# A change to a kernel

A Trainium2 kernel in raw Bass. Each change is traced through the code before it is run; then its result is given, and at the end why.

## The inputs

From the reference program:

~~~python
D_MODEL = 1024
BATCH = 1
SEQ = 1024
DEPTH = 1
MEM_LEN = 256
EXPAND = 2
D_MIX = EXPAND * D_MODEL
GLA_HEADS = 4
GLA_HEAD_K = 128
GLA_HEAD_V = 256
GLA_KEY_WIDTH = GLA_HEADS * GLA_HEAD_K
GLA_VAL_WIDTH = GLA_HEADS * GLA_HEAD_V
GLA_LOWRANK = 16
GLA_GATE_TAU = 16.0
HGRN_HEADS = 4
HGRN_HEAD_DIM = 128
HGRN_WIDTH = HGRN_HEADS * HGRN_HEAD_DIM
LB_FLOOR = 1e-30
XATTN_HEADS = 4
XATTN_HEAD_DIM = 128
XATTN_WIDTH = XATTN_HEADS * XATTN_HEAD_DIM
SPLIT_SIZES = (GLA_KEY_WIDTH, GLA_KEY_WIDTH, GLA_VAL_WIDTH, GLA_LOWRANK,
               HGRN_WIDTH, HGRN_WIDTH, HGRN_WIDTH,
               XATTN_WIDTH,
               D_MIX)
D_IN_PROJ = 6160
CHUNK = 16
NORM_EPS = 1e-6
GRID_W = 64
CTX_LEN = 256
N_MIXERS = 2
N_CONV_LAYERS = (DEPTH + N_MIXERS - 1) // N_MIXERS
N_DELTA_LAYERS = DEPTH // N_MIXERS
CONV_WIDTH = 31
DN_HEADS = 8
DN_HEAD_DIM = D_MODEL // DN_HEADS
DN_SHORT_CONV = 5
DN_CHUNK = 64
N_DIRS = 2
DN_QKV = 3 * D_MODEL
FFN_HIDDEN = 4 * D_MODEL
EPS = 1e-6
def setup_inputs(seed=0):
    out = dict(first_inputs(seed))
    for name, value in second_inputs(seed + 1).items():
        if name != "x":
            out[name + "_2"] = value
    return out
def setup_inputs(seed=0):
    import zlib
    import numpy as np
    out = dict(_drawn_inputs(seed))
    spreads = {}
    factors = {'gla_b_gate': 3.319,
     'norm1_g_2': 8.0,
     'norm2_g_2': 17.492,
     'final_g_2': 19.491,
     'conv_b_pw1_2': 8.0,
     'conv_b_dw_2': 8.0,
     'conv_ln_g_2': 23.051,
     'conv_ln_b_2': 23.63,
     'conv_b_pw2_2': 40.894}
    for name, (base, spread) in spreads.items():
        noise = np.random.default_rng([zlib.crc32(name.encode()), seed]).standard_normal(out[name].shape)
        drawn = base * np.exp(spread * noise) if base else spread * noise
        out[name] = __import__('jax').numpy.asarray(drawn.astype(out[name].dtype))
    for name, factor in factors.items():
        out[name] = (out[name] * factor).astype(out[name].dtype)
    return out
~~~

## The kernel

This version passes the check below. Parts that the changes do not touch are left out, as marked.

~~~python
from contextlib import ExitStack
import numpy as np
import concourse.bass as bass
from concourse import mybir
F32 = mybir.dt.float32
F32R = mybir.dt.float32r
U8 = mybir.dt.uint8
ALU = mybir.AluOpType
ACT = mybir.ActivationFunctionType
AXX = mybir.AxisListType.X
T = 1024
D = 1024
NT = T // 128
KT = D // 128
EPS = 1e-6
SCALE = 128.0 ** -0.5
# ... lines 17 to 24 left out
HG = 8
NW = 4
RATE = [0.9, 1.1, 2.0, 1.5, 0.85]
# ... lines 28 to 33 stand in the diff
VOFF, _o = {}, 0
for _n, _c in VECS:
    VOFF[_n] = _o
# ... lines 37 to 46 stand in the diff
        plan += [("hi", p, 0), ("hi", p, 1)]
    plan += [("xq", h) for h in range(4)]
    plan += [("gate", e) for e in range(5)]
# ... lines 50 to 76 left out
class Queue:
# ... lines 78 to 87 left out
    def dma(self, chan, fn, *waits):
        ws = list(flat(waits))
        for w in ws:
            if isinstance(w, Op):
                w.needed = True
        op = Op(self, fn, ws)
        chan.count += 16
        self.ops.append((op, chan.sem))
        return Dma(chan.sem, chan.count)
    def number(self):
        n = 0
        for op, sem in self.ops:
            if sem is None and op.needed:
                n += 1
            op.count = n
    def emit(self, eng):
        seen = {}
        for op, dsem in self.ops:
            for w in op.waits:
                sem = w.sem if isinstance(w, Dma) else w.q.sem
                if seen.get(id(sem), 0) < w.count:
# ... lines 109 to 111 left out
            if dsem is not None:
# ... lines 113 to 118 left out
class Ring:
    def __init__(self, items):
        self.items, self.n, self.free = items, 0, [None] * len(items)
    def take(self):
        i = self.n % len(self.items)
        self.n += 1
        return i, self.items[i], self.free[i]
def build_program(nc, wall, wmod, xT, memT, vecs, gup, ident_d, masks_d, out, oscr):
    es = ExitStack()
    with es:
# ... lines 129 to 131 left out
        def at(name, cols, dt, off):
            assert off + cols * size[dt] <= END, (name, off + cols * size[dt] - END)
            return nc.alloc_sbuf_tensor_at(name, [128, cols], dt, offset=off)
        def take(name, cols, dt=F32):
            o = base[0]
            base[0] += (cols * size[dt] + 31) // 32 * 32
            return at(name, cols, dt, o)
        hb0 = base[0]
# ... lines 140 to 143 left out
        RAW = at("RAW", NW * 1024, F32, wl0)
# ... lines 145 to 151 left out
        RES = take("RES", 8 * T)
        x0 = base[0]
        K4 = 4096
        BANKS = [es.enter_context(nc.psum_tensor(f"B{i}", [128, 512], F32))[:, :] for i in range(8)]
        def sem(name):
            return es.enter_context(nc.semaphore(name))
        PE, AC, DV, PO, SP = (Queue(sem(f"s_{n}")) for n in ("pe", "act", "dve", "pool", "sp"))
        G, S, O = Ring(BANKS[0:3]), Ring(BANKS[3:6]), Ring(BANKS[6:8])
        def chan(name):
            return Chan(sem(name))
        def vcol(name, i=0):
            o = VOFF[name] + i
            return vec[:, o:o + 1]
# ... lines 165 to 167 left out
        def copy(o, i, *w, scale=None):
            if scale is None:
                return AC(lambda e: e.activation(o, i, ACT.Copy), *w)
            return AC(lambda e: e.activation(o, i, ACT.Copy, scale=scale), *w)
        def act(o, i, f, *w, **kw):
            return AC(lambda e: e.activation(o, i, f, **kw), *w)
        def tt(o, a, b, op, *w, q=None):
            return (q or DV)(lambda e: e.tensor_tensor(o, a, b, op), *w)
        def ts(o, a, s1, s2, op0, op1, *w, q=None):
            if s2 is None:
                return (q or DV)(lambda e: e.tensor_scalar(o, a, s1, None, op0), *w)
            return (q or DV)(lambda e: e.tensor_scalar(o, a, s1, s2, op0, op1), *w)
        def stt(o, a, s, b, op0, op1, *w):
            return DV(lambda e: e.scalar_tensor_tensor(out=o, in0=a, scalar=s, in1=b, op0=op0, op1=op1), *w)
        def mm(o, l, r, st, sp, *w, skip=False):
            return PE(lambda e: e.matmul(o, l, r, start=st, stop=sp, skip_group_check=skip), *w)
# ... lines 184 to 186 left out
        t_vec = SP.dma(chan("d_vec"), lambda e: e.dma_start(vec[:, :], vecs))
        t_ones = PO(lambda e: e.memset(ones[:, :], 1.0))
        mhalf = small[:, 0:8]
        t_mh = PO(lambda e: e.memset(mhalf, -0.5))
# ... lines 191 to 196 stand in the diff
            while len(load_tok) <= q:
# ... lines 198 to 206 stand in the diff
            while len(split_tok) < min(n_units, j + 3, len(load_tok)):
                u_split()
        def u_load():
            q = len(load_tok)
            raw = RAW[:, q % NW * 1024:q % NW * 1024 + 1024]
            load_tok[q] = SP.dma(raw_ch[q % NW], lambda e: e.dma_start(raw, wall[q, :, :]), done_tok.get(q - NW))
        def u_get(*kind):
            j = at_unit[0]
            assert UNITS[j] == kind, (UNITS[j], kind)
            at_unit[0] += 1
            u_advance(j)
            return (j,) + split_tok[j]
        def u_done(j, tok):
            done_tok[j] = tok
            u_advance(at_unit[0] - 1)
        bg, bg2 = [], []
        credit = [0.0]
        rate = [0.5]
        turn = [0]
        def tick(us):
            credit[0] += rate[0] * us
            while credit[0] >= 1.0 and (bg or bg2):
                credit[0] -= 1.0
# ... lines 230 to 235 stand in the diff
            step_in(lane)
        def step_in(lane):
            try:
                next(lane[0])
            except StopIteration:
                lane.pop(0)
        def drain(upto=0):
            while len(bg) > upto:
                step()
            while bg2 and not upto:
                step_in(bg2)
        PASS = 0.2133
        def gemm(outs, w, wt, rhs, rt, nk):
            hi, lo, th, tl = w
            toks = {}
            for k in range(nk):
                for n, (a, b, ta) in enumerate(((hi, 0, th), (hi, 1, th), (lo, 0, tl))):
                    for h, ps, free in outs:
                        toks[h] = mm(ps, wt(a, k), rhs(b, k, h), k == 0 and n == 0, k == nk - 1 and n == 2,
                                     ta, rt(b, k, h), free)
                tick(3 * PASS * len(outs))
            return toks
        def unit_k(a, k):
            return a[:, k * 128:(k + 1) * 128]
        hbt = {}
        def hb(part, k, h=None):
            o = part * 8 * T + k * T
            return HB[:, o:o + T] if h is None else HB[:, o + h * 512:o + h * 512 + 512]
# ... lines 264 to 274 left out
        def project(kind, evac, before=None):
            j, *w = u_get(*kind)
            held = []
            for h in range(2):
                i, bank, free = G.take()
                tok = gemm([(h, bank, free)], w, unit_k, hb, hb_tok, 8)[h]
                if before is None:
                    G.free[i] = evac(h, bank, tok)
                else:
                    held.append((h, bank, tok, i))
            u_done(j, tok)
            if before is not None:
                before()
                for h, bank, tok, i in held:
                    G.free[i] = evac(h, bank, tok)
            return tok
        def cut(x, h):
            return x[:, h * 512:(h + 1) * 512]
# ... lines 293 to 323 left out
        def sums(acc, tacc, tiles=range(NT), into=None, first=True, last=True):
            i, bank, free = into or S.take()
            for t in tiles:
                tok = mm(bank[:, t:t + 1], acc[:, t * 128:(t + 1) * 128], ones[:, 0:1],
                         first and (into is None or t == tiles[0]), last, tacc, t_ones, free, skip=True)
            return i, bank[:, tiles[0]:tiles[-1] + 1], tok
        def inv_root(o, i, div, *w):
            n = o.shape[1]
            a = ts(o, i, 1.0 / div, EPS, ALU.mult, ALU.add, *w)
            return a, PO(lambda e: e.tensor_tensor(o, o, mhalf[:, 0:n], ALU.pow), a, t_mh)
        def spread(r, tr_, dg, take, *w):
            n = r.shape[1]
            td = tt(dg.rearrange("p (c n) -> p c n", c=n), ident[:, :].unsqueeze(1).to_broadcast([128, n, 128]),
                    r.unsqueeze(2).to_broadcast([128, n, 128]), ALU.mult, tr_, t_ident, *w)
            i, ps, free = take()
            for h in range(n // 4):
                tok = mm(ps[:, h * 512:h * 512 + 512], ones[:, :], dg[:, h * 512:h * 512 + 512], True, True,
                         td, t_ones, free)
            return i, ps, tok
# ... lines 343 to 359 stand in the diff
            t_x[k] = SP.dma(x_ch[k], lambda e: e.dma_start(xr[k], xT[:, k, :]))
# ... lines 361 to 399 stand in the diff
                tok = mm(ob[:, :], ones[:, :], dg0[:, h * 512:h * 512 + 512], True, True, td, t_ones, free)
                t_R[0] = S.free[oi] = copy(R[:, h * 512:h * 512 + 512], ob[:, :], tok)
        for l in range(7):
            t_mask = DV(lambda e, l=l: e.tensor_copy(masks[:, l * 256:(l + 1) * 256].rearrange("p (c n) -> p c n", c=4),
                                                     mst[:, l * 64:(l + 1) * 64].unsqueeze(1).to_broadcast([128, 4, 64])),
                        t_mst)
        mt = [None] * 8
        def mem_norm():
# ... lines 408 to 433 left out
            for k in range(8):
# ... lines 435 to 437 left out
                th = copy(h_, mtm[:, :], t1)
                tl = tt(l_, mtm[:, :], h_.bitcast(F32), ALU.subtract, th)
                mt[k] = (th, tl)
            S.free[si] = tl
        o = x0 + K4
# ... lines 443 to 449 stand in the diff
        MK = at("MK", 1024, F32, o + 4 * K4)
        MV = at("MV", 1024, F32, o + 5 * K4)
        PP = at("PP", 768, F32, o + 6 * K4)
        PT = at("PT", 512, F32, o + 6 * K4 + 3072)
# ... lines 454 to 460 stand in the diff
        got = [G.take(), G.take(), G.take(), O.take()]
        toks = gemm_units([w0, w0, w1, w1], [(n % 2, bank, free) for n, (i, bank, free) in enumerate(got)],
# ... lines 463 to 507 stand in the diff
        SS = small[:, 32:40]
        RS = small[:, 40:48]
        fin_n = [0, 0]
        def finish(hh, dv, nw, e0, t_ss, t_o):
            cs = slice(4 * hh, 4 * hh + 4)
            a, tr_ = inv_root(RS[:, cs], SS[:, cs], dv, t_ss, st["SS"][hh])
# ... lines 514 to 546 left out
        def linear(s, tq, tk, tg, vb, v0, dv, tv, nw, e0, freed):
# ... lines 548 to 566 left out
            for l in range(7):
                H = 1 << l
# ... lines 569 to 598 left out
            for c in range(8):
# ... lines 600 to 614 left out
                oi, ob, free = O.take()
                tp = mm(ob[:, 0:dv], ch(AB, c), vc, True, c == 0, t_a[hh], tv, free)
                if c:
                    tp = mm(ob[:, 0:dv], ch(q, c), s_old, False, True, t_s, t_q[hh])
                    st["ST"][(c - 1) % 3] = [tp, t_n if c < 7 else None]
                if c < 7:
# ... lines 621 to 630 stand in the diff
                yield
            st["KT"], st["T"] = tkv, [[t_t, t_n]] * 2
            freed(tp)
        def cross(h, s, tq):
# ... lines 635 to 643 left out
                t1 = DV(lambda e: e.tensor_reduce(nm, bank[:, 0:256], AXX, ALU.max), tp, st["SS"])
# ... lines 645 to 662 left out
            def values_of(t, t_o):
                pt, tpt, t3, se = got[t]
                oi, ob, free = O.take()
                for m in range(2):
                    tp = mm(ob[:, 0:128], pt[:, m * 128:(m + 1) * 128], MV[:, m * 512 + h * 128:m * 512 + h * 128 + 128],
                            m == 0, m == 1, tpt, t_mv, free)
# ... lines 669 to 677 stand in the diff
                if t >= 2:
                    if t in (2, 6):
                        osb_ready((t - 2) // 4)
                        t_o = []
                    t_ss = values_of(t - 2, t_o)
# ... lines 683 to 693 left out
        def values(name, i, vslot):
            ja, *wa = u_get(name, i, 0)
            jb, *wb = u_get(name, i, 1)
            vb = VB[vslot]
            for hf in range(4):
                gi, ps, free = G.take()
                for tl_ in range(2):
                    t = 2 * hf + tl_
                    for k in range(8):
                        hi, lo, th, tl = wa if k < 4 else wb
                        for n, (a, b, tb) in enumerate(((0, hi, th), (1, hi, th), (0, lo, tl))):
                            tok = mm(ps[:, tl_ * 256:(tl_ + 1) * 256], hb(a, k)[:, t * 128:(t + 1) * 128],
                                     b[:, (k % 4) * 256:(k % 4 + 1) * 256], k == 0 and n == 0, k == 7 and n == 2,
                                     tb, hbt[k, 0][a], free)
                        tick(3 * PASS / 2)
                if hf == 3:
                    u_done(ja, tok)
                    u_done(jb, tok)
                for tl_ in range(2):
                    t = 2 * hf + tl_
                    tv = copy(vb[:, t * 256:(t + 1) * 256], ps[:, tl_ * 256:(tl_ + 1) * 256], tok, v_free[vslot], t_R,
# ... lines 715 to 720 stand in the diff
            s = nset % 2
            nset += 1
            q, k, g = sets[s]
            def q_out(hf, bank, tok):
                return stt(cut(q, hf), bank, SCALE, cut(R, hf), ALU.mult, ALU.mult, tok, set_free[s], t_R)
            def k_out(hf, bank, tok):
                return tt(cut(k, hf), bank, cut(R, hf), ALU.mult, tok, set_free[s], t_R)
            tqs, tks, ups = [None] * 2, [None] * 2, []
            def keep(into, f):
                def evac(hf, bank, tok):
                    into[hf] = f(hf, bank, tok)
# ... lines 732 to 738 stand in the diff
            for hf in range(2):
                gi, ps, free = G.take()
                tok = mm(ps, gupt[0:16, h * 128:(h + 1) * 128], GLR[0:16, hf * 512:(hf + 1) * 512], True, True,
                         t_glr, t_gup, free)
                t1 = act(cut(g, hf), ps, ACT.Abs, tok, set_free[s], bias=b)
                t2 = ts(ps, ps, b, 0.0, ALU.add, ALU.min, tok, t1)
                ups.append((gi, ps, t1, t2))
            t1 = act(g[:, :], g[:, :], ACT.Exp, ups[0][2], t1, scale=-1.0)
            t1 = act(g[:, :], g[:, :], ACT.Ln, t1, bias=1.0)
# ... lines 748 to 755 stand in the diff
            bg.append(linear(s, tqs, tks, tg, VB[h % 2], 0, 256, tv, lambda f: vcol("gla_nw", f), 2 * h, freed))
        lbw = small[:, 64:80]
# ... lines 758 to 761 left out
        t2 = DV(lambda e: e.reciprocal(pr, ex), t1)
        t2 = tt(pr, pr, ex, ALU.mult, t2)
        t2 = tt(ex, pr, pr, ALU.subtract, t2)
        t_fl = ts(fl, ex, FLOOR, None, ALU.max, None, t2)
        t_om = ts(om, ex, -1.0, 1.0, ALU.mult, ALU.add, t2)
        rate[0] = RATE[1]
        for pr_ in range(2):
            got = []
            for i in range(2):
# ... lines 771 to 780 left out
                project(("hq", h), h_out(q, tqs), lambda: drain(1 if i == 0 else 0))
# ... lines 782 to 797 left out
        rate[0] = RATE[2]
        for h in range(4):
# ... lines 800 to 805 left out
            project(("xq", h), xq_out, lambda: drain(1))
# ... lines 807 to 809 left out
        p2_done = [st["A"], st["KT"], st["T"], v_free, t_glr]
        tail = [None]
        xo = x0 + K4
        NM_ = 5
        GA = [at(f"GA{i}", 1024, F32, xo + i * K4) for i in range(2)]
        OI = [at(f"OI{i}", 1024, F32, xo + (2 + i) * K4) for i in range(2)]
        MX = [(at(f"MXH{i}", 1024, F32R, xo + (4 + 2 * i) * K4), at(f"MXL{i}", 1024, F32R, xo + (5 + 2 * i) * K4))
              for i in range(NM_)]
        MACC = [at(f"MACC{i}", 512, F32, xo + 14 * K4 + i * 2048) for i in range(2)]
        MRAW = at("MODRAW", 1536, F32, xo + 14 * K4 + 4096)
        ga_free, oi_free = [p2_done] * 2, [p2_done] * 2
        mx_free = [p2_done] * 2 + [None] * 3
        oi_ch = [chan("d_oi0"), chan("d_oi1")]
        mx_tok = {}
        def after_cross():
            drain()
# ... lines 826 to 836 stand in the diff
                i, bank, free = ring.take()
                tok = gemm([(h, bank, free)], w, unit_k, hb, hb_tok, 8)[h]
                t1 = ring.free[i] = tt(cut(ga, h), bank, cut(R, h), ALU.mult, tok, ga_free[s], t_R)
# ... lines 840 to 851 stand in the diff
        sc = small[:, 24:32]
        mod_ch = [chan(f"d_mod{i}") for i in range(3)]
# ... lines 854 to 889 left out
        x_tok = [None] * 8
        res = [RES[:, f * T:(f + 1) * T] for f in range(8)]
# ... lines 892 to 900 stand in the diff
            cs = slice(h * 512, (h + 1) * 512)
            if t_acc[h] is None:
                t_acc[h] = act(acc[:, cs], rh(f, h), ACT.Square, *w, **kw)
# ... lines 904 to 919 left out
        def wo_evac(g):
            def evac(f, h, bank, tok):
                t = rt_[f, h] = tt(rh(f, h), rh(f, h), bank, ALU.add, tok, rt_[f, h])
                if g == NG - 1:
                    add_sq(ACC1, f, h, sta, t, ga_free, oi_free)
                    add_sq(ACC2, f, h, stb, t, ga_free, oi_free, scale=vcol("fin_w", f))
                return t
# ... lines 927 to 941 stand in the diff
        B.free = G.free + S.free
        S = O
        R1, R2, RR, W1 = small[:, 80:88], small[:, 88:96], small[:, 96:104], small[:, 104:112]
# ... lines 945 to 949 left out
        def hs(x, h):
            return x[:, 4 * h:4 * h + 4]
# ... lines 952 to 961 left out
        def between_blocks(h):
# ... lines 963 to 968 left out
            t2 = tt(hs(R2, h), hs(RR, h), ss2, ALU.mult, t1, tp2)
            S.free[si] = t2
            _, tr2 = inv_root(hs(R2, h), hs(R2, h), D, t2)
            t_rr = tt(hs(RR, h), hs(R1, h), hs(R2, h), ALU.mult, tr2, t2)
            for _ in range(WAIT[1]):
# ... lines 974 to 979 stand in the diff
        t_r1 = [None] * 2
        for g in range(NG):
# ... lines 982 to 1002 left out
        drain()
        p4 = [None]
        xo = x0
# ... lines 1006 to 1011 left out
        UPH, UPL = at("UPH", UPW, F32R, hb0), at("UPL", UPW, F32R, hb0 + UPW * 4)
# ... lines 1013 to 1041 left out
        def conv_pool(f, ui, up, tu):
            co = seg(CO[f])
            t = act(co, tap(up, 0), ACT.Identity, tu, p4, scale=wcol(f, 0), bias=vcol("b_dw", f))
            for k in range(1, TAPS):
                i = k % 2
                tp_ = act(seg(PR[i]), tap(up, k), ACT.Copy, tu, conv_state["pool"][i], scale=wcol(f, k))
# ... lines 1048 to 1054 stand in the diff
            w = vcols("w_dw", 8 * TAPS)[:, f * TAPS:(f + 1) * TAPS]
            tw = copy(WTH[:, 0:TAPS], w, t_vec, free_hb)
            twl = tt(WTL[:, 0:TAPS], w, WTH[:, 0:TAPS].bitcast(F32), ALU.subtract, tw)
# ... lines 1058 to 1064 left out
            for k in range(TAPS):
# ... lines 1066 to 1068 left out
                for n, (d, u, td) in enumerate(((dh, UPH, tdh), (dh, UPL, tdh), (dl, UPH, tdl))):
                    for h in range(2):
                        tok = mm(got[h][1], d[:, :], tap(u, k)[:, h * 8:(h + 1) * 8, :], k == 0 and n == 0,
                                 k == TAPS - 1 and n == 2, td, tu[h], got[h][2])
                dfree[k % 4] = tok
                tick(6 * PASS)
# ... lines 1075 to 1094 stand in the diff
        rate[0] = 1.0
        got = [u_get("pa", 0), u_get("pg", 0), u_get("pa", 1)]
        banks = {}
        bg.append(between_blocks(1))
        for h in range(2):
            if h == 1:
                drain()
# ... lines 1102 to 1106 left out
                    u_done(j, toks[n])
        p4[0] = [rt_[7, 0], rt_[7, 1], hbt[7, 0], hbt[7, 1], tm_free, sqn["free"], sta, stb, t_r1]
        conv_state.update(sg=p4, dve=p4, pool=[p4, p4])
# ... lines 1110 to 1116 stand in the diff
            for h in range(2):
                i, bank, free = B.take()
                out_.append((i, bank, gemm([(h, bank, free)], w, unit_k, hb, hb_tok, 8)[h]))
            u_done(j, out_[1][2])
            return out_
        for f in range(8):
# ... lines 1123 to 1126 left out
            for h in range(2):
                (ai, ab, atok), (gi, gb, gtok) = a_b[h], g_b[h]
                t1 = B.free[gi] = act(cut(SG, h), gb, ACT.Sigmoid, gtok, conv_state["sg"], bias=vcol("b_pw1", 8 + f))
                tu = B.free[ai] = stt(seg(up)[:, 8 * h:8 * h + 8, PAD:PAD + SEG], ab.rearrange("p (s t) -> p s t", s=8),
                                      vcol("b_pw1", f), seg(SG)[:, 8 * h:8 * h + 8, :], ALU.add, ALU.mult,
                                      atok, t1, ufree)
# ... lines 1133 to 1148 stand in the diff
            ln["mu"] = B.free[into[0]] = ts(M6, into[1][:, 0:8], 1.0 / (6 * 128), None, ALU.mult, None, tp)
        def shift_rows():
            ln["m6b"] = []
            for h in range(2):
                i, Rb, tR = spread(hs(M6, h), ln["mu"], cut(DG6, h), B.take, last_pw1)
                B.free[i] = copy(cut(M6B, h), Rb, tR, last_pw1)
                ln["m6b"].append(B.free[i])
        def squares(f, t_y, h=None):
# ... lines 1157 to 1161 left out
            for t in [4 * hh + n for hh in ws for n in range(4)]:
                ln["v"] = tp = mm(vsum[1][:, t:t + 1], YT[i][:, t * 128:(t + 1) * 128], ones[:, 0:1],
                                  f == 0 and t == 0, f == 7, q, vsum[2], skip=True)
# ... lines 1165 to 1175 stand in the diff
        done = [[], []]
        for f in (6, 7):
            for h in range(2):
# ... lines 1179 to 1194 left out
        c_all = list(co_tok)
        lo_ = xo + 8 * K4
# ... lines 1197 to 1204 stand in the diff
        t2 = tt(RV, RV, D2, ALU.subtract, t1, t2)
        t_rv = PO(lambda e: e.tensor_tensor(RV, RV, mhalf, ALU.pow), t2, t_mh)
# ... lines 1207 to 1211 left out
        for h in range(2):
            (ri, Rb, tR), (di, Db, tD) = sp[h]
            for f in range(8):
# ... lines 1215 to 1218 left out
                t2 = tt(ch_, ch_, Db, ALU.subtract, tD, t1)
                t3 = act(z[:, :], ch_, ACT.Silu, t2, zf[i], scale=vcol("ln_g", f), bias=vcol("ln_b", f))
                th = copy(hb(0, f, h), z[:, :], t3, hb_free[0])
                tl = tt(hb(1, f, h), z[:, :], hb(0, f, h).bitcast(F32), ALU.subtract, th, hb_free[0], q=PO)
# ... lines 1223 to 1233 stand in the diff
        ACC3 = at("ACC3", 1024, F32, xo)
        sqn["buf"], sqn["free"], sqn["n"] = [at(f"SQ3{i}", 512, F32, xo + K4 + i * 2048) for i in range(4)], [p5] * 4, 0
# ... lines 1236 to 1249 left out
        ta = ts(A2, modcol[:, 32:40], 1.0, None, ALU.add, None, t_mod[8], t_mod[9])
# ... lines 1251 to 1253 left out
        def before_mlp(h):
            for _ in range(WAIT[0]):
                yield
            si, ss, tp = sums(ACC3, st3[h], range(4 * h, 4 * h + 4))
            S.free[si], tr_ = inv_root(hs(R3, h), ss, D, tp)
            for _ in range(WAIT[2]):
# ... lines 1260 to 1265 stand in the diff
        mlp_in = [None, None]
        def plain(f):
            return [(f, unit_k)]
        rate[0] = 1.0
        tok = by_halves([(("pw2", f), plain(f)) for f in range(3)], hb, hb_tok, 8, pw2_evac, outer=True)
# ... lines 1271 to 1277 left out
        tok = by_halves([(("pw2", f), plain(f)) for f in (5, 6, 7)], hb, hb_tok, 8, pw2_evac, first_half_done)
        drain()
        hb_free[0] = tok
        NH = 2 * GT
        HID = [(at(f"HIDH{i}", 1024, F32R, xo + (2 * i) * K4), at(f"HIDL{i}", 1024, F32R, xo + (2 * i + 1) * K4))
               for i in range(NH)]
        RL = at("RL", 512, F32, xo + 2 * NH * K4)
# ... lines 1285 to 1332 left out
        got = [u_get("w1", i) for i in range(3)]
        held = []
        for h in range(2):
            if h == 1:
                drain()
# ... lines 1338 to 1350 left out
        for g in range(HG):
# ... lines 1352 to 1357 left out
            else:
# ... lines 1359 to 1363 left out
                drain()
                bg.append(last_norm(1))
                drain()
# ... lines 1367 to 1388 left out
def lay_out(inputs):
# ... lines 1390 to 1392 left out
    w1, w2 = f["mlp_w1_2"][0], f["mlp_w2_2"][0]
    OFF = {}
    at = 0
# ... lines 1396 to 1439 left out
    xT = f["x"][0].T.reshape(8, 128, T).transpose(1, 0, 2)
# ... lines 1441 to 1443 left out
    for l in range(7):
        H = 1 << l
# ... lines 1446 to 1458 left out
    oscr = nc.dram_tensor("oscr", (16, 128, T), F32, kind="Internal").ap()
# ... lines 1460 to 1462 left out
~~~

## The check

Each version is built for the chip and then run in the instruction-level simulator with its race detector on. The run must end, and the outputs must be finite and agree with the reference within bounds. A version can fail by a data race, a semaphore race, a deadlock, NaN or inf, wrong values, a read of memory that it has not written, or a refusal by the build. The simulator fills memory that was never written with NaN and refuses most reads of bytes that still belong to an earlier tile.

## Change 1, to the kernel above

~~~diff
--- before.py
+++ after.py
@@ -28,6 +28,7 @@
 WAIT = [3, 9, 3]
 CONV = ["dve", "pool", "dve", "dve", "pool", "dve", "dve", "pe"]
 LN_AT = 14
+AHEAD = 2.5
 VECS = [("norm_w", 8), ("b_gate", 4), ("gla_nw", 2), ("lb", 4), ("hgrn_nw", 1), ("mem_nw", 8), ("x_nw", 1),
         ("fin_w", 8), ("c", 8), ("b_mod", 48), ("n1", 8), ("n2", 8), ("fin_g", 8), ("b_pw1", 16),
         ("w_dw", 8 * TAPS), ("b_dw", 8), ("ln_g", 8), ("ln_b", 8), ("b_pw2", 8)]
@@ -37,10 +38,11 @@
     _o += _c
 NV = _o
 def unit_plan():
-    plan = [("glr",), ("gq", 0)] + [("mk", i) for i in range(4)] + [("mv", i) for i in range(4)]
+    plan = [("glr",)]
     for h in range(4):
-        plan += [("gq", h)] if h else []
-        plan += [("gk", h), ("gv", h, 0), ("gv", h, 1)]
+        plan += [("gq", h), ("gk", h), ("gv", h, 0), ("gv", h, 1)]
+        if h == 0:
+            plan += [("mk", i) for i in range(4)] + [("mv", i) for i in range(4)]
     for p in range(2):
         for h in (2 * p, 2 * p + 1):
             plan += [("hq", h), ("hf", h)]
@@ -191,6 +193,7 @@
         raw_ch = [chan(f"d_raw{i}") for i in range(NW)]
         n_units = len(UNITS)
         load_tok, split_tok, done_tok = {}, {}, {}
+        hi_by = [AC]
         at_unit = [0]
         def u_split():
             q = len(split_tok)
@@ -198,9 +201,13 @@
                 u_load()
             s = slice(q % NW * 1024, q % NW * 1024 + 1024)
             raw, hi, lo = RAW[:, s], WH[:, s], WL[:, s]
-            th = copy(hi, raw, load_tok[q], done_tok.get(q - NW))
+            if hi_by[0] is AC:
+                th = copy(hi, raw, load_tok[q], done_tok.get(q - NW))
+            else:
+                th = ts(hi, raw, 1.0, 0.0, ALU.mult, ALU.add, load_tok[q], done_tok.get(q - NW), q=PO)
             tl = tt(lo, raw, hi.bitcast(F32), ALU.subtract, load_tok[q], th, q=PO)
             split_tok[q] = (hi, lo, th, tl)
+            now["pool"] += 2.3
         def u_advance(j):
             while len(load_tok) < min(n_units, j + NW) and (len(load_tok) < NW or len(load_tok) - NW in done_tok):
                 u_load()
@@ -230,6 +237,23 @@
                 step()
             if not (bg or bg2):
                 credit[0] = min(credit[0], 1.0)
+            now["pe"] += us
+            for lane in lanes:
+                while lanes[lane] and now[lane] < now["pe"] + AHEAD:
+                    lane_step(lane)
+        lanes = {"dve": [], "pool": []}
+        now = {"pe": 0.0, "dve": 0.0, "pool": 0.0}
+        COST = {"dve": 1.2, "pool": 2.35}
+        def lane_add(lane, work):
+            if not lanes[lane]:
+                now[lane] = max(now[lane], now["pe"])
+            lanes[lane].append(work)
+        def lane_step(lane):
+            now[lane] += COST[lane]
+            step_in(lanes[lane])
+        def lanes_step():
+            lane = min((x for x in lanes if lanes[x]), key=lambda x: now[x])
+            lane_step(lane)
         def step():
             turn[0] += 1
             lane = bg2 if (bg2 and turn[0] % 2) or not bg else bg
@@ -343,17 +367,15 @@
         xr = [RES[:, k * T:(k + 1) * T] for k in range(8)]
         o = x0
         R = at("R", 1024, F32, o)
-        sq = [at(f"p0sq{i}", 1024, F32, o + (1 + i) * K4) for i in range(2)]
-        acc0 = at("p0acc", 1024, F32, o + 3 * K4)
+        sq = [at(f"p0sq{i}", 1024, F32, o + i * K4) for i in (1, 2, 4, 5)]
+        acc0, acc1 = at("p0acc0", 1024, F32, o + 3 * K4), at("p0acc1", 1024, F32, o + 6 * K4)
         dg0 = at("p0dg", 1024, F32, o + 4 * K4)
-        mraw = at("mraw", 8 * 256, F32, o + 6 * K4)
-        mem_end = o + 6 * K4 + 3 * 8192
-        mhi = at("mhi", 8 * 256, F32R, o + 6 * K4 + 8192)
-        mlo = at("mlo", 8 * 256, F32R, o + 6 * K4 + 16384)
-        macc = at("macc0", 256, F32, mem_end)
-        msq = at("msq", 256, F32, mem_end + 1024)
-        mdg = at("mdg", 256, F32, mem_end + 2048)
-        mtm = at("mtm", 256, F32, mem_end + 3072)
+        macc, msq, mdg, mtm = (at(f"mem{i}", 256, F32, o + 8 * K4 + i * 1024) for i in range(4))
+        mraw = at("mraw", 8 * 256, F32, o + 9 * K4)
+        mhi = at("mhi", 8 * 256, F32R, o + 11 * K4)
+        mlo = at("mlo", 8 * 256, F32R, o + 15 * K4)
+        mst = at("mst", 448, F32, o + 17 * K4)
+        gupt = at("gupt", 512, F32, o + 17 * K4 + 2048)
         x_ch = [chan(f"d_x{k}") for k in range(8)]
         t_x = [None] * 8
         def load_x(k):
@@ -361,39 +383,48 @@
         load_x(0)
         u_load()
         load_x(1)
+        load_x(2)
         u_load()
-        for k in range(2, 8):
+        for k in range(3, 8):
             load_x(k)
         t_mem = SP.dma(chan("d_mem"), lambda e: e.dma_start(mraw[:, :], memT))
         u_load()
-        mst = at("mst", 448, F32, x0 + 13 * K4)
         t_mst = SP.dma(chan("d_mask"), lambda e: e.dma_start(mst[:, :], masks_d))
-        gupt = at("gupt", 512, F32, x0 + 67 * 1024 - 2048)
         t_gup = SP.dma(chan("d_gup"), lambda e: e.dma_start(gupt[0:16, :], gup))
-        sqf = [None, None]
+        u_load()
+        sqf, ta = [None] * 4, [None, None]
         for k in range(8):
-            th = copy(hb(0, k), xr[k], t_x[k], t_vec, scale=vcol("norm_w", k))
-            tl = stt(hb(1, k), xr[k], vcol("norm_w", k), hb(0, k).bitcast(F32), ALU.mult, ALU.subtract, th)
+            w = vcol("norm_w", k)
+            if k % 2:
+                th = ts(hb(0, k), xr[k], w, 0.0, ALU.mult, ALU.add, t_x[k], t_vec, q=PO)
+            else:
+                th = copy(hb(0, k), xr[k], t_x[k], t_vec, scale=w)
+            tl = stt(hb(1, k), xr[k], w, hb(0, k).bitcast(F32), ALU.mult, ALU.subtract, th)
             hbt[k, 0] = hbt[k, 1] = (th, tl)
+            if k in (0, 2):
+                u_split()
+            a, q = k % 2, (DV, PO)[k % 2]
+            acc = (acc0, acc1)[a]
             if k < 2:
-                u_split()
-            if k == 0:
-                ta = act(acc0[:, :], xr[0], ACT.Square, t_x[0])
+                ta[a] = act(acc[:, :], xr[k], ACT.Square, t_x[k])
                 continue
-            q = act(sq[k % 2][:, :], xr[k], ACT.Square, t_x[k], sqf[k % 2])
-            ta = tt(acc0[:, :], acc0[:, :], sq[k % 2][:, :], ALU.add, q, ta)
-            sqf[k % 2] = ta
-        last_x = [hbt[7, 0], ta]
+            i = 2 * a + k // 2 % 2
+            t = act(sq[i][:, :], xr[k], ACT.Square, t_x[k], sqf[i])
+            ta[a] = sqf[i] = tt(acc[:, :], acc[:, :], sq[i][:, :], ALU.add, t, ta[a], q=q)
+        hi_by[0] = PO
+        last_x = [hbt[6, 0], hbt[7, 0], ta]
         xr_r = small[:, 16:24]
         t_R = [None]
         def x_stats():
-            si, ss, tp = sums(acc0, ta)
-            S.free[si], tr_ = inv_root(xr_r, ss, D, tp)
-            yield
-            yield
-            yield
+            into = S.take()
+            sums(acc0, ta[0], range(8), into, True, False)
+            i, ss, tp = sums(acc1, ta[1], range(8), into, False, True)
+            S.free[i], tr_ = inv_root(xr_r, ss, D, tp)
+            for _ in range(4):
+                yield
             td = tt(dg0[:, :].rearrange("p (c n) -> p c n", c=8), ident[:, :].unsqueeze(1).to_broadcast([128, 8, 128]),
                     xr_r.unsqueeze(2).to_broadcast([128, 8, 128]), ALU.mult, tr_, t_ident)
+            yield
             yield
             for h in range(2):
                 oi, ob, free = S.take()
@@ -443,7 +474,8 @@
         KT_ = at("KT", 1024, F32, o + 0 * K4)
         VB = [at(f"VB{i}", 2048, F32, o + (1 + 2 * i) * K4) for i in range(2)]
         ST = at("ST", 768, F32, o + 5 * K4)
-        GLR = at("GLR", 1024, F32, o + 5 * K4 + 3072)
+        GLR = at("GLR", 1024, F32, o + 6 * K4)
+        DUMP = at("DUMP", 256, F32, o + 7 * K4)
         o = x0 + 36 * 1024
         OSB = at("OSB", 2048, F32, o)
         OT = [at(f"OT{i}", 512, F32, o + 8192 + i * 2048) for i in range(4)]
@@ -454,7 +486,7 @@
         sets = [[at(f"set{i}{n}", 1024, F32, res0 + (3 * i + a) * K4) for a, n in enumerate("qkg")] for i in range(2)]
         TB = at("TB", 1024, F32, res0 + 6 * K4)
         AB = at("AB", 1024, F32, res0 + 7 * K4)
-        bg2 += [x_stats(), mem_norm()]
+        S = Ring(BANKS[3:5])
         rate[0] = 0.8
         j0, *w0 = u_get("glr")
         j1, *w1 = u_get("gq", 0)
@@ -463,45 +495,30 @@
                           unit_k, hb, hb_tok, 8)
         u_done(j0, toks[1])
         u_done(j1, toks[3])
-        drain()
-        tq0 = [None] * 2
+        bg2 += [x_stats(), mem_norm()]
+        step()
+        j2, *w2 = u_get("gk", 0)
+        got += [O.take(), (2, BANKS[5], None)]
+        for h in range(2):
+            toks.append(gemm([(h,) + got[4 + h][1:]], w2, unit_k, hb, hb_tok, 8)[h])
+        u_done(j2, toks[5])
+        while t_R[0] is None or len(bg2) > 1:
+            step()
+        tq0, tk0 = [None] * 2, [None] * 2
+        q, k, g = sets[0]
         for h in range(2):
             t_glr = G.free[h] = tt(cut(GLR[0:16, :], h), got[h][1][0:16, :], cut(R[0:16, :], h), ALU.mult, toks[h],
-                                   t_R, last_x, mt)
-            tq0[h] = stt(cut(sets[0][0], h), got[2 + h][1], SCALE, cut(R, h), ALU.mult, ALU.mult, toks[2 + h], last_x)
-        G.free[2], O.free[0] = tq0
-        def m_rhs(part, k):
-            return (mhi, mlo)[part][:, k * 256:(k + 1) * 256]
-        t_mk, t_mv = [], []
-        mk_w = [mt, t_mask]
-        for h in range(4):
-            j, hi, lo, th, tl = u_get("mk", h)
-            gi, ps, free = G.take()
-            for k in range(8):
-                for n, (a, b) in enumerate(((hi, 0), (hi, 1), (lo, 0))):
-                    tok = mm(ps[:, 0:256], unit_k(a, k), m_rhs(b, k), k == 0 and n == 0, k == 7 and n == 2,
-                             th if a is hi else tl, mt[k], free)
-            u_done(j, tok)
-            G.free[gi] = copy(MK[:, h * 256:(h + 1) * 256], ps[:, 0:256], tok, last_x, mk_w)
-            t_mk.append(G.free[gi])
-        mv_b = [G.take() for m in range(2)]
-        for u in range(4):
-            j, hi, lo, th, tl = u_get("mv", u)
-            for kk in range(2):
-                k = 2 * u + kk
-                for m in range(2):
-                    for n, (a, b) in enumerate(((0, hi), (1, hi), (0, lo))):
-                        tok = mm(mv_b[m][1],
-                                 (mhi, mlo)[a][:, k * 256 + m * 128:k * 256 + m * 128 + 128],
-                                 b[:, kk * 512:(kk + 1) * 512], k == 0 and n == 0, k == 7 and n == 2,
-                                 th if b is hi else tl, mt[k], mv_b[m][2])
-            u_done(j, tok)
-        for m in range(2):
-            t_mv = G.free[mv_b[m][0]] = copy(cut(MV, m), mv_b[m][1], tok, last_x, mk_w)
-        p0_done = [last_x, t_R[0], tok, t_mask, t_glr]
+                                   t_R, last_x)
+        for h in range(2):
+            tq0[h] = stt(cut(q, h), got[2 + h][1], SCALE, cut(R, h), ALU.mult, ALU.mult, toks[2 + h], last_x)
+            tk0[h] = tt(cut(k, h), got[4 + h][1], cut(R, h), ALU.mult, toks[4 + h], last_x)
+        G.free[2], O.free[0], O.free[1] = tq0[0], tq0[1], tk0[0]
+        S_free = S.free
+        S = Ring(BANKS[3:6])
+        S.free = S_free + [tk0[1]]
+        p0_done = [last_x, t_R[0], t_glr]
         ot_ring = Ring(OT)
         ot_ch = [chan(f"d_ot{i}") for i in range(4)]
-        ot_ring.free = [p0_done] * 4
         ot_out = {}
         st = {"A": [p0_done] * 2, "T": [p0_done] * 2, "KT": p0_done, "OSB": [p0_done] * 2, "ST": [p0_done] * 3,
               "SS": [None] * 2, "PP": [p0_done] * 3, "PT": [p0_done] * 2}
@@ -621,10 +638,10 @@
                     s_old, t_s = new, t_n
                 os_ = OSB[:, c * dv:(c + 1) * dv]
                 t_c = copy(os_, ob[:, 0:dv], tp, st["OSB"])
-                t_ss = AC(lambda e, ob=ob, c=c: e.activation(ob[:, 256:256 + dv], ob[:, 0:dv], ACT.Square,
-                                                             accum_out=SS[:, c:c + 1]), tp, st["SS"][hh])
+                O.free[oi] = t_c
+                t_ss = AC(lambda e, os_=os_, c=c: e.activation(DUMP[:, 0:dv], os_, ACT.Square,
+                                                               accum_out=SS[:, c:c + 1]), t_c, st["SS"][hh], p0_done)
                 t_o.append(t_c)
-                O.free[oi] = t_ss
                 st["A"][hh] = tp
                 if c % 4 == 3:
                     finish_later(hh, dv, nw, e0, t_ss, t_o)
@@ -669,9 +686,9 @@
                 st["PT"][t % 2] = tp
                 os_ = OSB[:, t * 128:(t + 1) * 128]
                 t4 = copy(os_, ob[:, 0:128], tp, t3, st["OSB"], scale=se)
-                t_ss = AC(lambda e: e.activation(ob[:, 256:384], os_, ACT.Square, accum_out=SS[:, t:t + 1]),
+                O.free[oi] = t4
+                t_ss = AC(lambda e: e.activation(DUMP[:, 0:128], os_, ACT.Square, accum_out=SS[:, t:t + 1]),
                           t4, st["SS"])
-                O.free[oi] = t_ss
                 t_o.append(t4)
                 return t_ss
             for t in range(10):
@@ -715,6 +732,44 @@
                               scale=xr_r[:, t:t + 1])
                 G.free[gi] = tv
             return tv
+        t_mk, t_mv = [], []
+        def memory():
+            while bg2:
+                step_in(bg2)
+            def m_rhs(part, k):
+                return (mhi, mlo)[part][:, k * 256:(k + 1) * 256]
+            mk_w = [mt, t_mask]
+            for h in range(4):
+                j, hi, lo, th, tl = u_get("mk", h)
+                gi, ps, free = G.take()
+                for k in range(8):
+                    tick(3 * PASS / 2)
+                    for n, (a, b) in enumerate(((hi, 0), (hi, 1), (lo, 0))):
+                        tok = mm(ps[:, 0:256], unit_k(a, k), m_rhs(b, k), k == 0 and n == 0, k == 7 and n == 2,
+                                 th if a is hi else tl, mt[k], free)
+                u_done(j, tok)
+                G.free[gi] = copy(MK[:, h * 256:(h + 1) * 256], ps[:, 0:256], tok, last_x, mk_w)
+                t_mk.append(G.free[gi])
+            mv_b = [G.take() for m in range(2)]
+            for u in range(4):
+                j, hi, lo, th, tl = u_get("mv", u)
+                for kk in range(2):
+                    k = 2 * u + kk
+                    for m in range(2):
+                        tick(3 * PASS)
+                        for n, (a, b) in enumerate(((0, hi), (1, hi), (0, lo))):
+                            tok = mm(mv_b[m][1],
+                                     (mhi, mlo)[a][:, k * 256 + m * 128:k * 256 + m * 128 + 128],
+                                     b[:, kk * 512:(kk + 1) * 512], k == 0 and n == 0, k == 7 and n == 2,
+                                     th if b is hi else tl, mt[k], mv_b[m][2])
+                u_done(j, tok)
+            for m in range(2):
+                G.free[mv_b[m][0]] = copy(cut(MV, m), mv_b[m][1], tok, last_x, mk_w)
+            mem_done = [tok, mt]
+            t_mv.append([G.free[i] for i, bank, free in mv_b])
+            ot_ring.free = [[p0_done, mem_done]] * 4
+            st["OSB"] = [[p0_done, mem_done]] * 2
+            st["PP"], st["PT"] = [mem_done] * 3, [mem_done] * 2
         rate[0] = RATE[0]
         nset = 0
         for h in range(4):
@@ -732,7 +787,7 @@
                     return into[hf]
                 return evac
             if h == 0:
-                tqs = tq0
+                tqs, tks = tq0, tk0
             else:
                 project(("gq", h), keep(tqs, q_out), lambda: drain(1))
             b = vcol("b_gate", h)
@@ -748,8 +803,11 @@
             for hf, (gi, ps, _, t2) in enumerate(ups):
                 t3 = G.free[gi] = tt(cut(g, hf), ps, cut(g, hf), ALU.subtract, t2, t1)
             tg = act(g[:, :], g[:, :], ACT.Exp, t3, scale=1.0 / 16.0)
-            project(("gk", h), keep(tks, k_out))
+            if h:
+                project(("gk", h), keep(tks, k_out))
             tv = values("gv", h, h % 2)
+            if h == 0:
+                memory()
             def freed(tok, s=s, v=h % 2):
                 set_free[s] = tok
                 v_free[v] = tok
@@ -826,11 +884,16 @@
             tail[0] = [list(ot_out.values()), st["OSB"], st["PP"], st["PT"], st["SS"], set_free]
             for i in range(2, NM_):
                 mx_free[i] = [p2_done, tail[0]]
+        oi_tok = {}
+        def oi_load(e):
+            if e < 16:
+                s = e % 2
+                oi_tok[e] = SP.dma(oi_ch[s], lambda g: g.dma_start(OI[s][:, :], oscr[e, :, :]), oi_free[s],
+                                   ot_out[e, 0], ot_out[e, 1])
         def mixed(e, ring):
             j, *w = u_get("gate", e)
             s, m = e % 2, e % NM_
-            t_oi = SP.dma(oi_ch[s], lambda g: g.dma_start(OI[s][:, :], oscr[e, :, :]), oi_free[s],
-                          ot_out[e, 0], ot_out[e, 1])
+            t_oi = oi_tok[e]
             ga, oi, (hi, lo) = GA[s], OI[s], MX[m]
             freed, used = [], []
             for h in range(2):
@@ -840,12 +903,13 @@
                 t1 = act(cut(ga, h), cut(ga, h), ACT.Silu, t1)
                 t2 = tt(cut(ga, h), cut(ga, h), cut(oi, h), ALU.mult, t1, t_oi)
                 th = copy(cut(hi, h), cut(ga, h), t2, mx_free[m])
-                tl = tt(cut(lo, h), cut(ga, h), cut(hi, h).bitcast(F32), ALU.subtract, t2, th, mx_free[m])
+                tl = tt(cut(lo, h), cut(ga, h), cut(hi, h).bitcast(F32), ALU.subtract, t2, th, mx_free[m], q=PO)
                 used.append(t2)
                 freed.append(tl)
                 mx_tok[e, h] = (th, tl)
             u_done(j, tok)
             oi_free[s], ga_free[s] = used, freed
+            oi_load(e + 2)
             return tok
         modcol = modv[:, 0:48]
         t_mod = {}
@@ -892,9 +956,8 @@
         def rh(f, h):
             return RES[:, f * T + h * 512:f * T + h * 512 + 512]
         rt_ = {}
-        def load_res():
-            for f in range(8):
-                rt_[f, 0] = rt_[f, 1] = SP.dma(x_ch[f], lambda e, f=f: e.dma_start(res[f], xT[:, f, :]), p2_done, tail[0])
+        def load_res(f):
+            rt_[f, 0] = rt_[f, 1] = SP.dma(x_ch[f], lambda e, f=f: e.dma_start(res[f], xT[:, f, :]), p2_done, tail[0])
         sqn = {"free": [None] * 4, "n": 0, "buf": None}
         def add_sq(acc, f, h, t_acc, *w, scale=None):
             kw = {} if scale is None else {"scale": scale}
@@ -927,15 +990,18 @@
             return evac
         rate[0] = RATE[3]
         t_sc = act(sc, vcols("c", 8), ACT.Silu, t_vec)
+        oi_load(0)
+        oi_load(1)
         mixed(0, G)
         mixed(1, G)
         after_cross()
-        load_res()
         mod_free[:] = [tail[0]] * 3
         mod_st["acc"] = [tail[0], tail[0]]
         for n in range(3):
             mod_load(n)
         for e in range(2, 5):
+            for f in range(3 * e - 6, min(8, 3 * e - 3)):
+                load_res(f)
             mods(4)
             mixed(e, G)
         B = Ring(BANKS[0:6])
@@ -974,6 +1040,8 @@
                 yield
             si, Rb, tR = spread(hs(RR, h), t_rr, DG[:, h * 512:(h + 1) * 512], S.take, mod_st["acc"])
             for k in range(8):
+                if k:
+                    yield
                 t1 = modulated(k, h, TM, W1[:, k:k + 1], modcol[:, k:k + 1], Rb, tR, t_w1, t_mod[0], t_mod[1], mx_free[1])
             S.free[si] = t1
             t_r1[h] = tr1
@@ -1048,7 +1116,6 @@
                 t = tt(co, co, seg(PR[i]), ALU.add, tp_, t, q=PO)
                 conv_state["pool"][i] = t
                 yield
-                yield
             up_ring.free[ui] = tp_
             co_tok[f] = t
         def conv_pe(f, up, tus, free_hb, at_tap):
@@ -1075,20 +1142,18 @@
                 if k in at_tap:
                     at_tap[k]()
             return got, tok
-        lanes = {"dve": [], "pool": []}
-        def both():
-            while lanes["dve"] or lanes["pool"]:
-                for lst in lanes.values():
-                    if lst:
-                        try:
-                            next(lst[0])
-                        except StopIteration:
-                            lst.pop(0)
-                yield
+        DGR1 = at("DGR1", 1024, F32, hb0 + 7 * K4)
+        R1B = at("R1B", 1024, F32, xo + 17 * K4 + 2048)
+        t_r1b = []
+        def first_norm_rows():
+            for h in range(2):
+                i, Rb, tR = spread(hs(R1, h), t_r1[h], cut(DGR1, h), B.take, last_pw1)
+                t_r1b.append(copy(cut(R1B, h), Rb, tR, p4))
+                B.free[i] = t_r1b[-1]
         def take_up():
             ui, up, ufree = up_ring.take()
             while ufree is None:
-                step()
+                lanes_step()
                 ufree = up_ring.free[ui]
             up_ring.free[ui] = None
             return ui, up, ufree
@@ -1110,7 +1175,7 @@
         for i in range(4):
             pads = [seg(UP[i])[:, :, 0:PAD], seg(UP[i])[:, :, PAD + SEG:SEGP]]
             up_ring.free[i] = [DV(lambda e, p=p: e.memset(p, 0.0), p4) for p in pads]
-        rate[0] = RATE[4]
+        hi_by[0] = AC
         def product(*kind):
             j, *w = u_get(*kind)
             out_ = []
@@ -1133,16 +1198,16 @@
                 tus.append(tu)
             conv_state["sg"] = tus
             if CONV[f] != "pe":
-                lanes[CONV[f]].append({"dve": conv_dve, "pool": conv_pool}[CONV[f]](f, ui, up, tus))
-                if not bg:
-                    bg.append(both())
+                now["dve"] += 1.4
+                lane_add(CONV[f], {"dve": conv_dve, "pool": conv_pool}[CONV[f]](f, ui, up, tus))
         last_pw1 = g_b[1][2]
+        hi_by[0] = PO
         M6, DL, RV, D2, DR = (small[:, 120 + 8 * i:128 + 8 * i] for i in range(5))
         ln = {"y": [last_pw1] * 3, "n": 0}
         vsum, dsum = S.take(), S.take()
         def first_mean():
             while not all(co_tok[:6]):
-                step()
+                lanes_step()
             into = B.take()
             for f in range(6):
                 i, ss, tp = sums(CO[f], co_tok[f], range(8), into, f == 0, f == 5)
@@ -1165,11 +1230,12 @@
             ln["y"][i] = tp
         def shifted(f):
             co_tok[f] = tt(CO[f][:, :], CO[f][:, :], M6B[:, :], ALU.subtract, ln["m6b"], ln["mu"], co_tok[f], q=PO)
-        sched = {LN_AT: first_mean, LN_AT + 2: lambda: (shift_rows(), shifted(0), shifted(1))}
+        sched = {LN_AT - 8: first_norm_rows, LN_AT: first_mean, LN_AT + 2: lambda: (shift_rows(), shifted(0), shifted(1))}
         for f in range(2, 6):
             sched[LN_AT + 3 + 2 * (f - 2)] = lambda f=f: (shifted(f), squares(f - 2, co_tok[f - 2]))
         pe_banks, t_pe = conv_pe(7, up, tus, last_pw1, sched)
-        drain()
+        while lanes["dve"] or lanes["pool"]:
+            lanes_step()
         squares(4, co_tok[4])
         squares(5, co_tok[5])
         c6 = co_tok[6]
@@ -1197,8 +1263,6 @@
         DGV = at("DGV", 1024, F32, lo_)
         DGD = at("DGD", 1024, F32, lo_ + K4)
         ZT = [at(f"ZT{i}", 512, F32, lo_ + 2 * K4 + i * 2048) for i in range(6)]
-        DGR1 = at("DGR1", 1024, F32, lo_ + 5 * K4)
-        R1B = at("R1B", 1024, F32, lo_ + 6 * K4)
         t1 = S.free[dsum[0]] = ts(DL, dsum[1][:, 0:8], 1.0 / D, None, ALU.mult, None, td_)
         t2 = S.free[vsum[0]] = ts(RV, vsum[1][:, 0:8], 1.0 / D, EPS, ALU.mult, ALU.add, ln["v"])
         t1 = tt(D2, DL, DL, ALU.mult, t1)
@@ -1223,11 +1287,6 @@
                 zf[i] = tl
                 hbt[f, h] = (th, tl)
             B.free[ri], B.free[di] = t1, t2
-        t_r1b = []
-        for h in range(2):
-            i, Rb, tR = spread(hs(R1, h), t_r1[h], cut(DGR1, h), S.take, c_all)
-            S.free[i] = copy(cut(R1B, h), Rb, tR, c_all)
-            t_r1b.append(S.free[i])
         p5 = [hbt[7, 0], hbt[7, 1], t2, t3]
         GBV = small[:, 136:144]
         tgb = tt(GBV, modcol[:, 16:24], vcols("b_pw2", 8), ALU.mult, t_mod[4], t_mod[5])
@@ -1260,6 +1319,8 @@
                 yield
             si, Rb, tR = spread(hs(R3, h), tr_, DG3[:, h * 512:(h + 1) * 512], S.take, p5)
             for k in range(8):
+                if k:
+                    yield
                 t1 = modulated(k, h, TN, A2[:, k:k + 1], modcol[:, 24 + k:25 + k], Rb, tR, t_a2, t_mod[6], t_mod[7], p5)
             S.free[si] = t1
             mlp_in[h] = t1
~~~

### Trace

1. The diff, in order.
- AHEAD constant; `unit_plan` moves mk/mv behind head 0's gv.
- `u_split` can put `hi` on Pool.
- `tick` drives `lanes` by modelled time.
- Phase 0: new `sq`, `acc1`, `mem*`, `mraw/mhi/mlo`, `mst`, `gupt` addresses; odd k on Pool; `x_stats` sums two accumulators.
- `GLR` moves, `DUMP` is new.
- S becomes two banks, then three; gk 0 joins the start in banks 7 and 5.
- Square outputs go to `DUMP`.
- `memory()` is deferred.
- `oi_load` prefetch; `tl` on Pool; `load_res(f)` split.
- Extra yields in `between_blocks` and `before_mlp`.
- `DGR1`/`R1B` move; `first_norm_rows` at tap 6.

2. Unit order. The plan is glr, gq0, gk0, gv0 0, gv0 1, mk, mv, gq1. The code gets glr, gq, gk, then `values("gv", 0, 0)`, then `memory()`. The `assert UNITS[j] == kind` holds. Four loads are issued up front into NW=4 slots with no wait; the fifth waits `done_tok` of q-4. `now` is defined before the first `u_split` call in the k loop. The order agrees.

3. Can Pool's new work close a cycle? Every wait names an op created earlier in program order, and queues keep program order, so no cycle arises. Pool touches only SBUF here, never PSUM, as the Trainium skill's PSUM page demands.

4. Phase 0 buffers, in K4 from x0: R 0, sq 1, 2, 4, 5, acc0 3, dg0 4, acc1 6. dg0 shares bytes with `sq[2]`. `i = 2 * a + k // 2 % 2`: k=2→1, k=3→3, k=4→0, k=5→2, k=6→1, k=7→3. sq[2] is read by Pool at k=5. dg0 is written after `tr_`, which follows the sums over acc1 at `ta[1]` of k=7, which waits on the k=5 sum. Closed.

5. PSUM sums: acc0 with `first=True` starts only at t=0 and does not stop; acc1 has `first=False`, so its eight columns add. The first start clears the bank's bits, columns 1 to 7 overwrite, then acc1 accumulates. The rows are correct.

6. Could the S ring be taken while held? `step_in` advances `lane[0]` only, so `mem_norm` starts after `x_stats` has ended. Banks 3 and 4 serve them; gk runs in 7 and 5. The loop `while t_R[0] is None or len(bg2) > 1` ends x_stats. Then `S.free = S_free + [tk0[1]]` gives bank 5 its reader. A new ring keeps indices 0 and 1 for banks 3 and 4. No `linear` is in `bg` until after `memory()`, so mem_norm is the only S user. mem_norm's own lines are left out.

7. `last_x` covers AC and DV of k=6, Pool and DV of k=7, and both `ta`; set 0 over RES waits for it. `gq`, `gk` and GLR evacuations pass it. `G.free[2], O.free[0], O.free[1]` name the proper banks. Sound.

8. Memory region: mraw 9–11 under OSB, mhi 11–13 under OT, mlo 15–17 under PP and PT; MK 13, MV 14 are apart. `mem_done = [tok, mt]` goes to `ot_ring.free`, `st["OSB"]`, `st["PP"]` and `st["PT"]` before linear 0 is appended. Removed waits: `t_mask` leaves `p0_done`, but `t_glr` is a later DV op, and the skill's PSUM page calls the VectorE queue strict FIFO, so its count covers the mask copies. Closed.

9. DUMP. With `o = x0 + K4`, it lies at x0+8K4, 1024 bytes, over `mem0` (macc). The first write waits `t_c`, which waits OSB's `mt`, after mem_norm's use. Successive DUMP writes: each t_ss waits its `t_c`, an AC op queued after the previous t_ss; AC is strict FIFO. No reader exists.

10. Who else owns x0+8K4? `xo = x0 + K4`, and MXL1 is `xo + (5 + 2) * K4` = x0+8K4: the same bytes. `mx_free[1]` is `p2_done`, without `tail[0]`. Can cross(3) write DUMP after `mixed(1)` fills MXL1? `tl` waits `th`, an AC copy, so every DUMP write queued before `th` is finished. A DUMP write queued later would land on MXL1's first 128 columns, unordered against Pool's `tl`.

11. Count the steps. `mixed` ticks 3*0.2133 us per k; at RATE[3]=1.5 that is 0.96 steps. mixed(0) gives about 15, mixed(1) half 0 about 8, so near 23 steps run before that `tl`. cross(3) has ten t trips, with DUMP writes at t=2 to 9. With one yield a trip it is done, even alternating with finishers in bg2; with two yields a trip and alternation it may not be. The yields are in left-out lines. At RATE[2]=2.0, one xq product gives about 20 steps per head, which suggests a cross with its finishers takes about 20. This remains a possible fault, not shown.

12. `oi_load(0)` and `(1)` precede the mixes; `oi_load(e + 2)` follows the readers in `used`. Keys 2 to 6 are GLA rows finished earlier; lambdas bind per-call `s` and `e`. `load_res` covers 0–2, 3–5, 6–7 before the wo pass and keeps its waits. Fine.

13. Extra yields hold an S bank; `between_blocks` runs one at a time in `bg`, and `drain()` precedes each half that reads its rows. `before_mlp` is alike as far as the printed lines reach.

14. Conv lanes: `take_up` and `first_mean` step lanes only while work is pending, and the final loop empties both. An `up_ring` slot's None marks a lane still queued. `DGR1` at hb0+7K4 waits `last_pw1`; UPH and UPL begin at hb0 and their widths are left out. R1B at xo+17K4+2048 waits `p4`; its neighbours in that region are left out.

15. Weighing: the riskiest new access is DUMP beneath MXL1, which `th`'s place on the AC queue orders so long as cross(3) is queued out by then, as the step counts suggest. Everything else printed closes. The forecast is a pass, with a data race as the main alternative.

Verdict before the run: it passes the check (chance of passing: 60 in 100).

### Result

The version failed with a data race.

~~~text
RaceCondition: Single-core race (core 0)
WRITE(DUMP_82) without proper synchronization with prior op WRITE(MXL1_107) which is Pool instruction #130, but this WRITE is only synchronized with Pool instructions through #126.
Prior Instruction I-17108 :  PL TensorTensor wait:S[s_act]>=326 out=[dt.float32r@MXL1_107_set:[[1024, 128], [1, 512]]] in=[dt.float32@GA1_101_set:[[1024, 128], [1, 512]], dt.float32@MXH1_106_set:[[1024, 128], [1, 512]]] op=AluOpType.subtract  update:S[s_pool]++1
Current Instruction I-12083 : ACT Activation wait:S[s_act]>=328 out=[dt.float32@DUMP_82_set:[[256, 128], [1, 128]], dt.float32@small_57_set+39:[[176, 128], [1, 1]]] in=[dt.float32@OSB_83_set+896:[[2048, 128], [1, 128]], 0, 1, 0] func=ActivationFunctionType.Square  update:S[s_act]++1
~~~

## Trying a fix

Step 10 names it: `WRITE(DUMP_82)` is `cross(3)` at `t` = 7 (`OSB_83+896`, `small_57+39`), unordered after Pool #130, the `MXL1_107` half-0 `tl`; Pool is known through #126. DUMP needs bytes whose next owner waits `tail[0]`: `MODRAW`'s, just past PT.

~~~diff
--- before.py
+++ after.py
@@ -476,5 +476,5 @@
         ST = at("ST", 768, F32, o + 5 * K4)
         GLR = at("GLR", 1024, F32, o + 6 * K4)
-        DUMP = at("DUMP", 256, F32, o + 7 * K4)
+        DUMP = at("DUMP", 256, F32, x0 + 16 * K4 + 1024)
         o = x0 + 36 * 1024
         OSB = at("OSB", 2048, F32, o)
~~~

PT ends at x0+16*K4+1024, so DUMP's 1024 bytes follow it and stop before `mst`. `mlo` held them earlier, and `t_c` waits `mem_done` through OSB. `MODRAW` takes them after `after_cross`, with `mod_free` set to `tail[0]`, whose finisher tokens likely follow every square. The risks are left-out waits in `mod_load` and a later fault in the conv or norm layout that this race hid. Chance of passing: 72 in 100.

The patched version stopped with an error in the simulator.

~~~text
RuntimeError: I-7066: start=True matmul into B4 clears the has_written bits of its PSUM bank on partitions 0-127 while an accumulation group is still open there (no stop=True yet): that group's next start=False matmul would overwrite its partial sums instead of accumulating
~~~

### A second try, on top of the first

The DUMP race no longer shows; a fault it hid does. I-7066 starts a matmul in B4 while another group is open there. `B` has six banks. `conv_pe` likely takes two in its left-out lines and holds them through all `TAPS`. Before the change, `first_mean` took one and `shift_rows` two: five in all. The new `first_norm_rows`, at `LN_AT - 8`, takes two more. The last `spread` of `shift_rows` is then the seventh take and wraps onto the first bank of `conv_pe`; `take` returns its old free token, so nothing holds the start back. The rows need banks outside `B`. `S` has two, which `vsum` and `dsum` reserve but first use after tap 6. Using them first, then taking them for the sums with the copies' tokens, restores five takes.

~~~diff
--- before.py
+++ after.py
@@ -1147,8 +1147,10 @@
         t_r1b = []
         def first_norm_rows():
+            nonlocal vsum, dsum
             for h in range(2):
-                i, Rb, tR = spread(hs(R1, h), t_r1[h], cut(DGR1, h), B.take, last_pw1)
+                i, Rb, tR = spread(hs(R1, h), t_r1[h], cut(DGR1, h), S.take, last_pw1)
                 t_r1b.append(copy(cut(R1B, h), Rb, tR, p4))
-                B.free[i] = t_r1b[-1]
+                S.free[i] = t_r1b[-1]
+            vsum, dsum = S.take(), S.take()
         def take_up():
             ui, up, ufree = up_ring.take()
@@ -1205,5 +1207,5 @@
         M6, DL, RV, D2, DR = (small[:, 120 + 8 * i:128 + 8 * i] for i in range(5))
         ln = {"y": [last_pw1] * 3, "n": 0}
-        vsum, dsum = S.take(), S.take()
+        vsum = dsum = None
         def first_mean():
             while not all(co_tok[:6]):
~~~

Two takes of a two-bank ring leave its turn unchanged, so `vsum` and `dsum` keep their banks and gain the row copies as free tokens; `squares` passes `vsum[2]`. `B` returns to its earlier count. The risks are left-out lines that use `dsum` without its token, bytes of DGR1 or R1B that meet an unseen neighbour such as UPL, and later faults not yet reached. Chance of passing: 74 in 100.

The patched version passed the check.

The check passes, so the DUMP move and the bank change together are enough. The B4 stop came only after the race was gone. That `conv_pe` holds two `B` banks was a guess at left-out lines; the pass fits it. The waits of `mod_load` and the matmuls into `dsum` also stand in left-out lines, so that they are ordered rests on the pass alone. The race message gives `t` = 7 but no head: that the Square is one of `cross(3)` was inferred, and by the printed lines it could also be one of `cross(2)`. The patch cures both faults; the row copies stay at tap 6 and nothing of the change is given up. The bank change was not run without the DUMP move, and the patched version was not run on a chip.

## Why change 1 failed

SBUF bytes that pass from one compute instruction to the next user's compute instruction need an order from the last access of the old user to the first write of the new one, by a wait, an explicit drain, or a chain of these and queue order. `MXL1` is at `xo + (5 + 2 * i) * K4` with i = 1, and `mx_free[1]` is `p2_done`, which covers the `linear` state and not `cross`. Before the change no wait was needed: the squares went into columns 256 and up of their own `O` bank, and `O.free[oi] = t_ss` kept that bank until they were done.

The second fault has the rule of a ring: from the take of an item until its new token is put in `free`, it may be taken no more often than it has items, that take counted, unless the taker holds out for the new token as `take_up` does, since `take` hands out the next item with whatever token `free` still shows. Five takes fit the six banks of `B`; the change made seven, with the two inferred for `conv_pe` counted.

On a chip the values could be wrong: the Trainium skill's overview calls unsynchronised access to one memory a real hazard, and a Square landing last leaves squares in the low part that the output product presumably reads (not run).

The trace in hindsight. Step 10 found the right pair, bytes and missing wait. Step 11 left it open but leaned against it on a false inference: "a cross with its finishers takes about 20" was inferred from 20 ticked steps per xq product. That ignored `project(("xq", h), xq_out, lambda: drain(1))`: any head left over is forced down by `drain(1)`, so 20 ticks show nothing about how long a head lasts, and one generator may remain when `mixed(0)` begins. The printed `after_cross()` following `mixed(1, G)` shows that cross work is expected to be still pending then, and `mx_free[i]` is set to `tail[0]` only from i = 2. That was evidence against ordering by step count. Step 15 stated a condition that would do, that `cross(3)` is queued out before `th`, but took it as met from those counts; the first run shows a Square queued after `th`. The count of about 23 steps itself is right.

Step 14 looked at the addresses of `DGR1` and `R1B` and not at the banks that `first_norm_rows` takes, so step 15's "Everything else printed closes" passed over the second fault. The takes at taps 6, 14 and 16 are printed; only those of `conv_pe` are not.

To carry over. When a change adds a scratch buffer in a region whose later tenant starts without waiting for the work that writes the scratch, require an order between the two, by a wait, an explicit drain, or a chain of these and queue order; an estimated step count of background generators does not show one. When it adds takes from a ring, count all takes made while one item is held, its own take included.
